# A change to a kernel

A Trainium2 kernel in Tile. Each change is traced through the code before it is run; then its result is given, and at the end why.

## The inputs

From the reference program:

~~~python
D_MODEL = 1024
BATCH = 1
SEQ = 1024
DEPTH = 2
CHUNK = 64
Q_BLOCK = 128
HEAD_DIM = 64
A_HEADS = 4
A_VDIM = 2 * HEAD_DIM
B_HEADS = 8
B_LEFT_CHUNKS = 8
REL_CLIP = 128
C_HEADS = 4
C_QK_DIM = 64
C_V_DIM = 128
D_CHUNK = 128
D_GROUPS = 4
D_WIDTH = 512
D_FF = -(-(8 * D_MODEL) // (3 * 256)) * 256
A_W = A_HEADS * A_VDIM
B_W = B_HEADS * HEAD_DIM
C_W = C_HEADS * C_V_DIM
C_QK_W = C_HEADS * C_QK_DIM
IN_EVEN = 3 * A_W + 3 * B_W
IN_ODD = 2 * C_QK_W + 2 * C_W + 2 * D_WIDTH
MIX_EVEN = A_W + B_W
MIX_ODD = C_W + D_WIDTH
N_EVEN = (DEPTH + 1) // 2
N_ODD = DEPTH // 2
ALPHA = (2.0 * DEPTH) ** 0.25
BETA = (8.0 * DEPTH) ** -0.25
LN_EPS = 1e-5
NEG_INF = -1e30
kernel_name = 'hybrid_streaming_diffattn_band_retnet_sgu'
_first_inputs = setup_inputs
_narrow_inputs = setup_inputs
~~~

The reference program's inputs, by name, type and shape:

~~~text
x: float32 [1, 1024, 1024]
w_in_even: float32 [1, 1024, 3072]
lam_q1: float32 [1, 64]
lam_k1: float32 [1, 64]
lam_q2: float32 [1, 64]
lam_k2: float32 [1, 64]
diff_subln_g: float32 [1, 128]
rel_bias: float32 [1, 8, 257]
w_out_even: float32 [1, 1024, 1024]
w_in_odd: float32 [1, 1024, 2560]
ret_gn_g: float32 [1, 512]
ret_gn_b: float32 [1, 512]
sgu_ln_g: float32 [1, 512]
sgu_ln_b: float32 [1, 512]
sgu_w: float32 [1, 4, 128, 128]
sgu_b: float32 [1, 4, 128]
w_out_odd: float32 [1, 1024, 1024]
ln_mix_g: float32 [2, 1024]
ln_mix_b: float32 [2, 1024]
ffn_w_gate: float32 [2, 1024, 2816]
ffn_w_up: float32 [2, 1024, 2816]
ffn_w_down: float32 [2, 2816, 1024]
ln_ffn_g: float32 [2, 1024]
ln_ffn_b: float32 [2, 1024]
~~~

## The kernel

This version passes the check below. Parts that the changes do not touch are left out, as marked.

~~~python
import math
from contextlib import ExitStack
import numpy as np
import concourse.bass as bass
import concourse.tile as tile
from concourse import mybir
from concourse.masks import make_identity
from concourse._compat import with_exitstack
F32 = mybir.dt.float32
F32R = mybir.dt.float32r
AF = mybir.ActivationFunctionType
ALU = mybir.AluOpType
PSUM = bass.MemoryType.PSUM
DRAM = bass.MemoryType.DRAM
P = 128
D = 1024
KT = D // P
SEQ = 1024
NB = SEQ // P
DEPTH = 2
D_FF = 2816
ALPHA = (2.0 * DEPTH) ** 0.25
LAM_INIT = 0.8 - 0.6 * math.exp(0.0)
EPS = 1e-5
AHEAD = 2
NEG = -1e30
PASSES = ((0, 0), (0, 1), (1, 0))
# ... lines 28 to 34 left out
):
    nc = tc.nc
    V, A, G, T, S = nc.vector, nc.scalar, nc.gpsimd, nc.tensor, nc.sync
    const = ctx.enter_context(tc.tile_pool(name="const", bufs=1))
    xpool = ctx.enter_context(tc.tile_pool(name="xpool", bufs=4))
    wpool = ctx.enter_context(tc.tile_pool(name="wpool", bufs=8))
    rpool = ctx.enter_context(tc.tile_pool(name="rpool", bufs=3))
    small = ctx.enter_context(tc.tile_pool(name="small", bufs=4))
    dpool = ctx.enter_context(tc.tile_pool(name="dpool", bufs=1, space=DRAM))
    mmp = ctx.enter_context(tc.tile_pool(name="mmp", bufs=2, space=PSUM))
    ident = const.tile([P, P], F32, name="ident")
    make_identity(nc, ident)
    nident = const.tile([P, P], F32R, name="nident")
    V.tensor_scalar_mul(nident, ident, -1.0)
    nhalf = const.tile([P, 4], F32, name="nhalf")
    V.memset(nhalf, -0.5)
    def mm_tile(name):
        return mmp.tile([P, 512], F32, tag="mm", name=name)
    def split(dst, src):
        A.copy(dst[:, 0], src)
        V.tensor_sub(dst[:, 1], src, dst[:, 0].bitcast(F32))
    more_w, more_r = [], []
    turn = [0, 0]
    def w_unit(name, base=False):
        n = 8 + (more_w[-1][1] if more_w else 0)
        i = 0 if base else turn[0] % n
        turn[0] += not base
        return (wpool if i < 8 else more_w[-1][0]).tile([P, 2, 512], F32R, tag="w", name=f"w_{name}")
    def raw_tile(name):
        i = turn[1] % (3 + (more_r[-1][1] if more_r else 0))
        turn[1] += 1
        return (rpool if i < 3 else more_r[-1][0]).tile([P, 1024], F32, tag="raw", name=name)
    def load_raw(view, name):
        raw = raw_tile(f"raw_{name}")
        if len(view.shape) == 3:
            a, b = view.shape[1:]
            S.dma_start(raw[:, :a * b].rearrange("p (a b) -> p a b", a=a), view)
        else:
            S.dma_start(raw[:, :view.shape[1]], view)
        return raw
    def load_w(view, name, pick=None):
        raw = load_raw(view, name)
        r = []
        for i in (0, 1):
            w = (pick or w_unit)(f"{name}_{i}")
            split(w, raw[:, i * 512:(i + 1) * 512])
            r.append(w)
        return r
    def col_w(dram, c0, name):
        return load_w(dram[:, c0:c0 + P].rearrange("(k p) f -> p k f", p=P), name)
    def col2_w(dram, c0, name, pick=None):
        r = []
        for i in (0, 1):
            r += load_w(dram[512 * i:512 * i + 512, c0:c0 + 256].rearrange("(k p) f -> p k f", p=P), f"{name}_{i}", pick)
        return r
    def gemm_T(ps, w, xh):
        n = 0
        for k in range(KT):
            for a, b in PASSES:
                T.matmul(ps, w[k // 4][:, a, (k % 4) * P:(k % 4 + 1) * P], xh[k // 4][:, k % 4, b, :],
                         start=n == 0, stop=n == 3 * KT - 1)
                n += 1
            if k < KT - 1:
                yield 0.65
    def gemm_R(ps, ws, xh, b4):
        n = 0
        for k in range(KT):
            for a, b in PASSES:
                T.matmul(ps, xh[k // 4][:, k % 4, a, b4 * P:(b4 + 1) * P],
                         ws[k // 2][:, b, (k % 2) * 256:(k % 2) * 256 + 256], start=n == 0, stop=n == 3 * KT - 1)
                n += 1
            if k < KT - 1:
                yield 0.33
    def run(gen):
        for _ in gen:
            pass
    def x_tile(name, pool=None, tag="xT"):
        return (pool or xpool).tile([P, 4, 2, 512], F32R, tag=tag, name=name)
    def new_x(name):
        return [[x_tile(f"{name}_{h}{c}") for c in (0, 1)] for h in (0, 1)]
    def row_to_x(row, xt, b4, tpool, name, tag="tr", pe=False):
        ps = tpool.tile([P, 4, P], F32, tag=tag, name=f"xt_{name}")
        for j in range(4):
            T.matmul(ps[:, j], row[:, j * P:(j + 1) * P], ident, start=j == 0, stop=j == 3, is_transpose=True,
                     skip_group_check=True)
        sl = slice(b4 * P, (b4 + 1) * P)
        A.copy(xt[:, :, 0, sl], ps)
        if pe:
            T.matmul(ps, nident, xt[:, :, 0, sl], start=False, stop=True, skip_group_check=True)
            A.copy(xt[:, :, 1, sl], ps)
        else:
            V.tensor_sub(xt[:, :, 1, sl], ps, xt[:, :, 0, sl].bitcast(F32))
    def ln_stats(src, n, name, st=None):
        s0, st = st, small.tile([P, n, 6], F32, tag="st", name=f"st_{name}")
        if s0 is not None:
            V.tensor_copy(st[:, 0], s0)
        for j in range(s0 is not None, n):
            V.bn_stats(st[:, j], src[:, j * 512:(j + 1) * 512])
        mv = small.tile([P, 2], F32, tag="mv", name=f"mv_{name}")
        V.bn_aggr(mv, st.rearrange("p a b -> p (a b)"))
        rstd = small.tile([P, 1], F32, tag="rstd", name=f"rstd_{name}")
        V.tensor_scalar_add(rstd, mv[:, 1:2], EPS)
        G.tensor_tensor(rstd, rstd, nhalf[:, 0:1], op=ALU.pow)
        return mv, rstd
    def layer_norm(row, gb, n, name, act=False, st=None):
        mv, rstd = ln_stats(row, n, name, st)
        if act:
            nm = small.tile([P, 1], F32, tag="c", name=f"nm_{name}")
            V.scalar_tensor_tensor(nm, mv[:, 0:1], -1.0, rstd, op0=ALU.mult, op1=ALU.mult)
            A.activation(row, row, AF.Identity, bias=nm, scale=rstd)
            V.tensor_mul(row, row, gb[0])
            G.tensor_add(row, row, gb[1])
        else:
            V.scalar_tensor_tensor(row, row, mv[:, 0:1], gb[0], op0=ALU.subtract, op1=ALU.mult)
            V.scalar_tensor_tensor(row, row, rstd, gb[1], op0=ALU.mult, op1=ALU.add)
    def load_gb(pool, g, b, n, name):
        r = []
        for i, a in enumerate((g, b)):
            t = pool.tile([P, n], F32, tag=f"gb{i}_{n}", name=f"gb{i}_{name}")
            S.dma_start(t, a.partition_broadcast(P))
            r.append(t)
        return r
    class OutProj:
        def __init__(self, dram, res, name):
            self.dram, self.res, self.name, self.y = dram, res, name, [None, None]
            self.xo, self.w = [[], []], [[], []]
            self.o_rows = dpool.tile([KT, P, SEQ], F32, name=f"o_rows_{name}")
            self.kept = {}
        def take(self, k, h, o):
            if k < KT - 1:
                S.dma_start(self.o_rows[k, :, h * 512:(h + 1) * 512], o)
            else:
                self.kept[h] = o
        def split_o(self, c, h):
            xo = x_tile(f"xo_{self.name}_{h}{c}")
            self.xo[h].append(xo)
            sl = slice(h * 512, (h + 1) * 512)
            for k in (4 * c, 4 * c + 2):
                z = k % 4
# ... lines 174 to 180 left out
        def weights(self, c, nh):
            sl = slice(nh * 512, (nh + 1) * 512)
            for k in (4 * c, 4 * c + 2):
                self.w[c].append(load_w(self.dram[k * P:(k + 2) * P, sl].rearrange("(k p) f -> p k f", p=P),
                                        f"{self.name}{k}{nh}"))
        def product(self, c, nh, h, b4):
            ps = mm_tile(f"po_{self.name}")
            n = 0
            for k in range(4):
                for a, b in PASSES:
                    T.matmul(ps, self.xo[h][c][:, k, a, b4 * P:(b4 + 1) * P], self.w[c][2 * nh + k // 2][k % 2][:, b],
                             start=n == 0, stop=n == 11)
                    n += 1
                if k < 3:
                    yield 0.65
            return ps
        def first(self):
            for nh in (0, 1):
                self.weights(0, nh)
            for h in (0, 1):
                self.split_o(0, h)
            self.part = [xpool.tile([P, 4, 1024], F32, tag="xT", name=f"part_{self.name}_{h}") for h in (0, 1)]
            for nh in (0, 1):
                sl = slice(nh * 512, (nh + 1) * 512)
                for h in (0, 1):
                    for b4 in range(4):
                        if b4 % 2 == 0:
                            xr = load_raw(self.res(4 * h + b4, sl), f"xr_{self.name}_{h}{b4}{nh}")
                        ps = yield from self.product(0, nh, h, b4)
                        V.scalar_tensor_tensor(self.part[h][:, b4, sl], xr[:, (b4 % 2) * 512:(b4 % 2 + 1) * 512], ALPHA, ps,
                                               op0=ALU.mult, op1=ALU.add)
                        yield 0.65
                    if nh == 1 and h == 0 and 0 in self.kept:
                        self.split_o(1, 0)
                if nh == 0:
                    self.weights(1, 0)
        def middle(self):
            self.weights(1, 1)
            for h in (0, 1)[len(self.xo[0]) - 1:]:
                self.split_o(1, h)
        def second(self, h, b4):
            for nh in (0, 1):
                sl = slice(nh * 512, (nh + 1) * 512)
                ps = yield from self.product(1, nh, h, b4)
                V.tensor_add(self.y[h][:, b4, sl], ps, self.part[h][:, b4, sl])
                yield 0.65
    def even_mixer():
        with ExitStack() as st:
            vp = st.enter_context(tc.tile_pool(name="e_v", bufs=11))
            qp = st.enter_context(tc.tile_pool(name="e_qk", bufs=2))
            op_ = st.enter_context(tc.tile_pool(name="e_o", bufs=2))
            sp = st.enter_context(tc.tile_pool(name="e_s", bufs=2 * AHEAD + 2))
            bp = st.enter_context(tc.tile_pool(name="e_bias", bufs=2))
            tp = st.enter_context(tc.tile_pool(name="e_t", bufs=6))
            cp = st.enter_context(tc.tile_pool(name="e_c", bufs=1))
            scp = st.enter_context(tc.tile_pool(name="e_ps", bufs=3, space=PSUM))
            trp = st.enter_context(tc.tile_pool(name="e_tr", bufs=2, space=PSUM))
            pvp = st.enter_context(tc.tile_pool(name="e_pv", bufs=1, space=PSUM))
            xT = new_x("x0")
            def load_row(t):
                row = sp.tile([P, 1024], F32, tag="s", name=f"x_{t}") if t < 6 else raw_tile(f"x_{t}")
                S.dma_start(row, x[0, t * P:(t + 1) * P, :])
                return row
            def transposed_row(t, row):
                for c in (0, 1):
                    ps = scp.tile([P, 4, P], F32, tag="sc", name=f"xps_{t}_{c}")
                    for k in range(4):
                        T.transpose(ps[:, k], row[:, (4 * c + k) * P:(4 * c + k + 1) * P], ident)
                    sl = slice((t % 4) * P, (t % 4 + 1) * P)
                    xh = xT[t // 4][c]
                    A.copy(xh[:, :, 0, sl], ps)
                    V.tensor_sub(xh[:, :, 1, sl], ps, xh[:, :, 0, sl].bitcast(F32))
            op = OutProj(w_out_even[0], lambda t, sl: x[0, t * P:(t + 2) * P, sl].rearrange("(a p) f -> p a f", p=P), "e")
            w_in = w_in_even[0]
            qks, vts, loaded = {}, {}, {}
            seq = [(n, u) for u in range(8) for n in ("qk" if u % 2 else "qkv")]
            def weights(n, u):
                at = seq.index((n, u))
                for m, z in seq[at:at + 2]:
                    if (m, z) not in loaded:
                        qc = 128 * z if z < 4 else 1536 + 128 * (z - 4)
                        vc = (1024 if z < 4 else 2560) + 256 * ((z % 4) // 2)
                        loaded[m, z] = col2_w(w_in, vc, f"v{z}") if m == "v" else \
                            col_w(w_in, qc + (512 if m == "k" else 0), f"{m}{z}")
                return loaded[n, u]
            def project(u):
                k2 = qp.tile([P, 2, SEQ], F32R, tag="k", name=f"k_{u}")
                q2 = [None, None]
                qks[u] = q2, k2
                def product(nm, h):
                    ps = mm_tile(f"{nm}ps")
                    yield from gemm_T(ps, weights(nm, u), xT[h])
                    sl = slice(h * 512, (h + 1) * 512)
                    if nm == "q":
                        q = q2[h] = qp.tile([P, 3, 512], F32R, tag="q", name=f"q_{u}_{h}", bufs=3)
                    for m in (0, 1):
                        own, other = slice(m * 64, (m + 1) * 64), slice(64 - m * 64, 128 - m * 64)
                        hi, lo = (q[own, m], q[own, 2]) if nm == "q" else (k2[own, m, sl], k2[other, m, sl])
                        A.copy(hi, ps[own])
                        V.tensor_sub(lo, ps[own], hi.bitcast(F32))
                        if nm == "q":
                            S.dma_start(q[other, m].bitcast(F32), hi.bitcast(F32))
                    yield 0.65
                def values(ts):
                    ws = weights("v", u)
                    vt = vts.setdefault(u // 2, [])
                    for t in ts:
                        ps = mm_tile("vps")
                        yield from gemm_R(ps[:, :256], ws, xT[t // 4], t % 4)
                        if u < 4:
                            if t % 2 == 0:
                                two = vp.tile([P, 2, 256], F32, tag="v", name=f"v_{u}_{t}")
                            vt.append(two[:, t % 2])
                            A.copy(vt[t], ps[:, :256])
                        else:
                            vt.append(vp.tile([P, 2, 256], F32R, tag="v", name=f"v_{u}_{t}"))
                            split(vt[t], ps[:, :256])
                        yield 0.33
                for h in (0, 1):
                    for nm in "qk":
                        yield from product(nm, h)
                    if u % 2 == 0:
                        yield from values(range(4 * h, 4 * h + 4))
            biases, oTu = {}, {}
            def begin(u):
                if u < 4:
                    bias = biases[u] = bp.tile([P, 1280], F32, tag="bias", name=f"ab_{u}")
                    S.dma_start(bias[:, :1024], c_alibi[u])
                    V.memset(bias[0:64, 960:1024], 8 * NEG)
                    return
                bias = biases[u] = bp.tile([P, 2, 640], F32, tag="bias", name=f"bb_{u}")
                for m in (0, 1):
                    hd = 2 * (u - 4) + m
                    rv = tp.tile([P, 256], F32, tag="rv", name=f"rv_{hd}", bufs=1)
                    row = rel_ext[hd]
                    S.dma_start(rv, bass.AP(tensor=row.tensor, offset=row.offset + 1, ap=[[1, P], [1, 256]]))
                    bt = bias[:, m]
                    clip = small.tile([P, 1], F32, tag="clip", name=f"clip_{hd}")
                    S.dma_start(clip, row[256:257].partition_broadcast(P))
                    V.tensor_scalar_mul(bt[:, 384:640], rv[:, ::-1], 8.0)
                    V.tensor_scalar_mul(bt[:, 0:384], clip.broadcast_to([P, 384]), 8.0)
                    V.memset(bt[0:64, 576:640], 8 * NEG)
                    V.memset(bt[64:128, 0:64], 8 * NEG)
            class Block:
                def __init__(self, u, i):
                    self.u, self.i, self.a = u, i, u < 4
                    self.j0 = 0 if self.a else max(0, i - 4)
                    self.nb = i + 1 - self.j0
                    self.L = self.nb * P
                    self.nm = f"{u}_{i}"
                    step = 4 if self.a else 2
                    self.groups = [(g, min(step, self.nb - g)) for g in range(0, self.nb, step)]
                    self.t_p, self.t_v = (0.107, 0.22) if self.a else (0.214, 0.32)
                    self.cuts = [self.L] if self.L <= 512 else [384, 256] if self.L == 640 else [512, self.L - 512]
                    self.cost_s = 4 * sum(max(n / 2400, 0.1) for n in self.cuts)
                    self.cost_p = self.nb * (self.t_p + self.t_v) + 0.11
                def scores(self):
                    u, i, L = self.u, self.i, self.L
                    if i == 0:
                        begin(u)
                    q2, k2 = qks[u]
                    self.mx = small.tile([P, 2], F32, tag="mx", name=f"mx_{self.nm}")
                    self.sm = small.tile([P, 2], F32, tag="sm", name=f"sm_{self.nm}")
                    self.s = [sp.tile([P, 1024], F32, tag="s", name=f"s_{self.nm}_{m}") for m in (0, 1)]
                    m2 = small.tile([P, 2, 2], F32, tag="m2", name=f"m2_{self.nm}")
                    q, qb = q2[i // 4], slice(i % 4 * P, i % 4 * P + P)
                    at = 0
                    for c, n in enumerate(self.cuts):
                        kb = slice(self.j0 * P + at, self.j0 * P + at + n)
                        sc = [scp.tile([P, 512], F32, tag="sc", name=f"sc_{self.nm}_{m}_{c}") for m in (0, 1)]
                        for m in (0, 1):
                            T.matmul(sc[m][:, :n], q[:, m, qb], k2[:, m, kb], start=True, stop=False)
                        yield 2 * n / 2400
                        for m in (0, 1):
                            r = slice(m * 64, (m + 1) * 64)
                            T.matmul(sc[m][:, :n], q[r, 2, qb], k2[r, m, kb], start=False, stop=True)
                        for m in (0, 1):
                            bias = biases[u][:, 1024 - L + at:1024 - L + at + n] if self.a else \
                                biases[u][:, m, 640 - L + at:640 - L + at + n]
                            V.tensor_tensor_reduce(out=self.s[m][:, at:at + n], in0=sc[m][:, :n], in1=bias, scale=1.0,
                                                   scalar=-3.0e38, op0=ALU.add, op1=ALU.max, accum_out=m2[:, m, c:c + 1])
                        at += n
                        if c + 1 < len(self.cuts):
                            yield 2 * n / 2400
                    nc_ = len(self.cuts)
                    for m in (0, 1):
                        s = self.s[m]
                        V.scalar_tensor_tensor(self.mx[:, m:m + 1], m2[:, m, 0:1], m2[:, m, nc_ - 1:nc_], eighth,
                                               op0=ALU.max, op1=ALU.mult)
                        A.activation(s[:, :L], s[:, :L], AF.Exp, bias=self.mx[:, m:m + 1], scale=0.125,
                                     accum_out=self.sm[:, m:m + 1])
                    self.rs = small.tile([P, 2], F32, tag="rs", name=f"rs_{self.nm}")
                    V.reciprocal(self.rs, self.sm)
                    if self.a:
                        c = small.tile([P, 1], F32, tag="c", name=f"c_{self.nm}")
                        V.scalar_tensor_tensor(c, self.sm[:, 0:1], nlam, self.rs[:, 1:2], op0=ALU.mult, op1=ALU.mult)
                        V.scalar_tensor_tensor(self.s[0][:, :L], self.s[1][:, :L], c, self.s[0][:, :L],
                                               op0=ALU.mult, op1=ALU.add)
                    else:
                        A.activation(self.s[0][:, :L], self.s[0][:, :L], AF.Copy, scale=self.rs[:, 0:1])
                        V.tensor_scalar_mul(self.s[1][:, :L], self.s[1][:, :L], self.rs[:, 1:2])
                    yield 2 * n / 2400
                def transposes(self, z):
                    g, n = self.groups[z]
                    ps = trp.tile([P, 4, P], F32, tag="tr", name=f"pt_{self.nm}_{z}")
# ... lines 386 to 389 left out
                            at += 1
                    if not self.a:
                        hi, lo = (tp.tile([P, 4, P], F32R, tag="pt", name=f"pts_{self.nm}_{z}{b}") for b in (0, 1))
                        A.copy(hi[:, :at], ps[:, :at])
                        V.tensor_sub(lo[:, :at], ps[:, :at], hi[:, :at].bitcast(F32))
                        return hi, lo
                    pt = tp.tile([P, 4, P], F32, tag="pt", name=f"pts_{self.nm}_{z}")
                    if z % 2:
                        V.tensor_copy(pt[:, :at], ps[:, :at])
                    else:
                        A.copy(pt[:, :at], ps[:, :at])
                    return pt
                def weighted(self, z, pt):
                    g, n = self.groups[z]
                    if z == 0:
                        self.o = pvp.tile([P, 2, P], F32, tag="pv", name=f"pv_{self.nm}")
                    c0 = (self.u % 2) * P
                    for j in range(n):
                        v = vts[self.u // 2][self.j0 + g + j]
                        first, end = g + j == 0, g + j == self.nb - 1
                        if self.a:
                            T.matmul(self.o[:, 0], pt[:, j], v[:, c0:c0 + P], start=first, stop=end)
                        else:
                            for n, (a, b) in enumerate(PASSES):
                                T.matmul(self.o, v[:, a, c0:c0 + P], pt[b][:, 2 * j:2 * j + 2], start=first and n == 0, stop=end and n == 2)
                def scale(self):
                    osb = self.osb = tp.tile([P, P], F32, tag="osb", name=f"osb_{self.nm}")
                    o, rs = self.o[:, 0], self.rs
                    sq = small.tile([P, 1], F32, tag="sq", name=f"sq_{self.nm}")
                    A.activation(osb, o, AF.Square, scale=rs[:, 0:1], accum_out=sq)
                    V.tensor_scalar(sq, sq, 1.0 / P, EPS, op0=ALU.mult, op1=ALU.add)
                    G.tensor_tensor(sq, sq, nhalf[:, 0:1], op=ALU.pow)
                    V.tensor_scalar(osb, o, rs[:, 0:1], sq, op0=ALU.mult, op1=ALU.mult)
                def dst(self):
                    if self.i % 4 == 0:
                        oTu[self.u, self.i // 4] = op_.tile([P, 512], F32, tag="oT", name=f"oT_{self.nm}")
                    at = self.i % 4 * P
                    return oTu[self.u, self.i // 4][:, at:at + P]
                def taken(self):
                    if self.i % 4 == 3:
                        op.take(self.u, self.i // 4, oTu[self.u, self.i // 4])
                def out(self):
                    ps = trp.tile([P, P], F32, tag="tr", name=f"ot_{self.nm}")
                    T.transpose(ps, self.osb, ident)
                    V.tensor_scalar_mul(self.dst(), ps, g8)
                    self.taken()
                def evacuate(self):
                    dst = self.dst()
                    for m in (0, 1):
                        r = slice(m * 64, (m + 1) * 64)
                        V.tensor_copy(dst[r], self.o[r, m])
                    self.taken()
                def values(self, last):
                    G_ = len(self.groups)
                    pts = []
                    lag = 1 if self.a else 2
                    for z in range(G_ + lag):
                        if z < G_:
                            pts.append(self.transposes(z))
                            yield self.t_p * self.groups[z][1]
                        if z == G_ // 2 and last is not None and last.a:
                            last.out()
                            yield 0.107
                        if z >= lag:
                            self.weighted(z - lag, pts[z - lag])
                            yield self.t_v * self.groups[z - lag][1]
                    if self.a:
                        self.scale()
                    else:
                        self.evacuate()
            rows = [load_row(t) for t in range(4)]
            weights("q", 0)
            rows += [load_row(t) for t in range(4, NB)]
            for t in range(4):
                transposed_row(t, rows[t])
            def projections():
                for u in range(8):
                    yield from project(u)
                yield from op.first()
            fill = projections()
            due = {5: 4, 8: 5, 11: 6, 13: 7}
            for n in range(16):
                next(fill)
                if n in due:
                    transposed_row(due[n], rows[due[n]])
            lv = tp.tile([P, 4, 64], F32, tag="rv", name="lv", bufs=1)
            for j, a in enumerate((lam_q1, lam_k1, lam_q2, lam_k2)):
                S.dma_start(lv[:, j], a[0].partition_broadcast(P))
            ld = cp.tile([P, 2], F32, name="ld")
            for j in (0, 1):
                V.tensor_tensor_reduce(out=lv[:, 2 * j], in0=lv[:, 2 * j], in1=lv[:, 2 * j + 1], scale=1.0, scalar=0.0,
                                       op0=ALU.mult, op1=ALU.add, accum_out=ld[:, j:j + 1])
            A.activation(ld, ld, AF.Exp)
            nlam = cp.tile([P, 1], F32, name="nlam")
            V.tensor_sub(nlam, ld[:, 1:2], ld[:, 0:1])
            V.tensor_scalar_add(nlam, nlam, -LAM_INIT)
            g8 = cp.tile([P, 1], F32, name="g8")
            S.dma_start(g8, diff_subln_g.rearrange("a p -> p a"))
            V.tensor_scalar_mul(g8, g8, 1.0 - LAM_INIT)
            eighth = cp.tile([P, 1], F32, name="eighth")
            V.memset(eighth, -0.125)
            blocks = [Block(u, i) for u in range(8) for i in range(NB)]
            N = len(blocks)
            S_ = N + AHEAD
            main = [(blocks[t].cost_s if t < N else 0) + (blocks[t - AHEAD].cost_p if t >= AHEAD else 0) for t in range(S_)]
            due, total = [], 0.0
            for u in range(8):
                for h in (0, 1):
                    total += 10.4
                    due.append((total, 8 * u + 4 * h - 2))
                    if u % 2 == 0:
                        total += 10.6
                        due.append((total, 8 * u + 4 * h + AHEAD - 1))
            due.append((total + 38, S_ - 1))
            due = [d for d in due if d[1] >= 0]
            done, owed = 10.4, 0.0
            def emit(gens, rate):
                nonlocal owed, done
                while gens:
                    for g in list(gens):
                        cost = next(g, None)
                        if cost is None:
                            while g in gens:
                                gens.remove(g)
                            continue
                        owed += cost * rate
                        while owed > 0:
                            c = next(fill, 1e9)
                            owed -= c
                            done += c
            for t in range(S_):
                s = blocks[t] if t < N else None
                p = blocks[t - AHEAD] if 0 <= t - AHEAD < N else None
                q = blocks[t - AHEAD - 1] if 0 <= t - AHEAD - 1 < N else None
                level = max((w - done + sum(main[t:d + 1])) / (d + 1 - t) for w, d in due if d >= t)
                rate = max(level - main[t], 0) / main[t]
                v, s = [p.values(q)] if p else [], [s.scores()] * (1 if s.a else 2) if s else []
                emit(v + s, rate)
            run(fill)
            op.middle()
            return op
    def odd_mixer(xT, zw0, res):
        with ExitStack() as st:
            p2 = st.enter_context(tc.tile_pool(name="o_2", bufs=2))
            cp = st.enter_context(tc.tile_pool(name="o_c", bufs=1))
            p1 = st.enter_context(tc.tile_pool(name="o_1", bufs=1))
            smp = st.enter_context(tc.tile_pool(name="o_ps", bufs=4, space=PSUM))
            trp = st.enter_context(tc.tile_pool(name="o_tr", bufs=2, space=PSUM))
            w_in = w_in_odd[0]
            op = OutProj(w_out_odd[0], res, "o")
            op_ = st.enter_context(tc.tile_pool(name="o_o", bufs=2))
            decay = cp.tile([P, 4, P], F32, name="decay")
            S.dma_start(decay, c_decay)
            qdec = cp.tile([P, 2, P], F32, name="qdec")
            S.dma_start(qdec, c_qdec)
            kdec = cp.tile([P, 4], F32, name="kdec")
            S.dma_start(kdec, c_kdec)
            gng = cp.tile([P, 4], F32, name="gng")
            S.dma_start(gng, ret_gn_g[0].rearrange("(h p) -> p h", p=P))
            gnb = cp.tile([P, 4], F32, name="gnb")
            S.dma_start(gnb, ret_gn_b[0].rearrange("(h p) -> p h", p=P))
            lngb = load_gb(cp, sgu_ln_g[0], sgu_ln_b[0], 512, "sgu")
            bsb = cp.tile([P, 4, P], F32, name="bsb")
            S.dma_start(bsb, sgu_b[0].partition_broadcast(P))
            wsr = p2.tile([P, 4, P], F32, tag="tmp", name="wsr")
# ... lines 555 to 557 left out
            wsT = cp.tile([P, 4, P], F32, name="wsT")
            zv = p1.tile([P, NB, 512], F32, name="zv")
            def ws_transposed():
                ps = trp.tile([P, 4, P], F32, tag="tr", name="wsps")
                for g in range(4):
                    T.transpose(ps[:, g], wsr[:, g], ident)
                A.copy(wsT, ps)
                yield 0.44
# ... lines 566 to 578 left out
            def proj_T(c0, name, evac):
                w = col_w(w_in, c0, name)
                for h in (0, 1):
                    ps = mm_tile(f"{name}ps")
                    yield from gemm_T(ps, w, xT[h])
                    evac(ps, slice(h * 512, (h + 1) * 512))
                    yield 0.65
            class Retention:
                def __init__(self, p):
                    self.p = p
                def qkv(self):
                    p = self.p
                    qT = self.qT = p2.tile([P, SEQ], F32, tag="qT", name=f"oq_{p}")
                    kT = self.kT = p2.tile([P, SEQ], F32, tag="kT", name=f"ok_{p}")
                    yield from proj_T(p * P, f"oq{p}", lambda ps, sl: A.copy(qT[:, sl], ps))
                    yield from proj_T(256 + p * P, f"ok{p}", lambda ps, sl: A.copy(kT[:, sl], ps))
                    self.qd = p2.tile([P, NB, P], F32, tag="qd", name=f"qd_{p}")
                    V.tensor_mul(self.qd, qT.rearrange("p (c l) -> p c l", c=NB),
                                 qdec[:, p:p + 1, :].broadcast_to([P, NB, P]))
                    v = self.v = p2.tile([P, NB, 256], F32, tag="v", name=f"ov_{p}")
# ... lines 599 to 604 left out
                def gates(self):
                    gt = self.gt = p1.tile([P, 2, SEQ], F32, tag="gt", name=f"og_{self.p}")
                    for z in (0, 1):
                        yield from proj_T(1024 + (2 * self.p + z) * P, f"og{self.p}{z}",
                                          lambda ps, sl, z=z: A.activation(gt[:, z, sl], ps, AF.Silu))
                def states(self):
                    p = self.p
                    kr = p1.tile([P, NB, P], F32, tag="kr", name=f"kr_{p}")
                    for g in (0, 1):
                        ps = trp.tile([P, 4, P], F32, tag="tr", name=f"krps_{p}")
# ... lines 615 to 620 left out
                    sts = self.sts = p1.tile([P, NB, P], F32, tag="sts", name=f"sts_{p}")
                    V.memset(sts[:, 0], 0.0)
                    for c in range(NB - 1):
                        ps = smp.tile([P, 2, P], F32, tag="sm", name=f"kv_{p}_{c}")
                        T.matmul(ps.rearrange("p a b -> p (a b)"), kr[:, c], self.v[:, c], start=True, stop=True)
                        for z in (0, 1):
                            r = slice(z * 64, (z + 1) * 64)
                            V.scalar_tensor_tensor(sts[r, c + 1], sts[r, c], (1.0 - 2.0 ** (-5.0 - (2 * p + z))) ** P,
                                                   ps[r, z], op0=ALU.mult, op1=ALU.add)
                        yield 0.3
                def scores(self, i):
                    z, c4 = i % 2, 4 * (i // 2)
                    h, r = 2 * self.p + z, slice(z * 64, (z + 1) * 64)
                    nm = f"{self.p}_{i}"
                    ps = smp.tile([P, 4, P], F32, tag="sm", name=f"rs_{nm}")
                    for e in range(4):
                        sl = slice((c4 + e) * P, (c4 + e + 1) * P)
                        T.matmul(ps[:, e], self.kT[r, sl], self.qT[r, sl], start=True, stop=True)
                    sT = self.sT[i] = p2.tile([P, 4, P], F32, tag="sT", name=f"sT_{nm}")
                    V.tensor_mul(sT, ps, decay[:, h:h + 1, :].broadcast_to([P, 4, P]))
                def values(self, i):
                    z, c4 = i % 2, 4 * (i // 2)
                    r = slice(z * 64, (z + 1) * 64)
                    nm = f"{self.p}_{i}"
                    po = smp.tile([P, 4, P], F32, tag="sm", name=f"ro_{nm}")
                    for e in range(4):
                        c = c4 + e
                        T.matmul(po[:, e], self.sT[i][:, e], self.v[:, c, z * P:(z + 1) * P], start=True, stop=False)
                        T.matmul(po[:, e], self.qd[r, c], self.sts[r, c], start=False, stop=True)
                    mv = small.tile([P, 4, 2], F32, tag="mv4", name=f"mv4_{nm}")
                    for e in range(4):
                        s6 = small.tile([P, 6], F32, tag="s6", name=f"s6_{nm}_{e}")
                        V.bn_stats(s6, po[:, e])
                        V.bn_aggr(mv[:, e], s6)
                    rstd = small.tile([P, 4], F32, tag="rstd4", name=f"rstd4_{nm}")
                    V.tensor_scalar_add(rstd, mv[:, :, 1], EPS)
                    G.tensor_tensor(rstd, rstd, nhalf, op=ALU.pow)
                    orow = self.orow[i] = p2.tile([P, 4, P], F32, tag="orow", name=f"orow_{nm}")
                    for e in range(4):
                        V.tensor_scalar(orow[:, e], po[:, e], mv[:, e, 0:1], rstd[:, e:e + 1],
                                        op0=ALU.subtract, op1=ALU.mult)
                def out(self, i):
                    z, c4 = i % 2, 4 * (i // 2)
                    h = 2 * self.p + z
                    pt = trp.tile([P, 4, P], F32, tag="tr", name=f"rt_{self.p}_{i}")
                    for e in range(4):
                        T.transpose(pt[:, e], self.orow[i][:, e], ident)
                    sl = slice(c4 * P, (c4 + 4) * P)
                    dst = self.oT[z][:, sl]
                    V.tensor_scalar(dst, pt.rearrange("p a b -> p (a b)"), gng[:, h:h + 1], gnb[:, h:h + 1],
                                    op0=ALU.mult, op1=ALU.add)
                    V.tensor_mul(dst, dst, self.gt[:, z, sl])
                    op.take(h, i // 2, dst)
                def heads(self):
                    self.sT, self.orow = {}, {}
                    yield from self.states()
                    self.oT = [op_.tile([P, SEQ], F32, tag="oT", name=f"oTr_{self.p}{z}") for z in (0, 1)]
# ... lines 678 to 687 left out
            def mix(g):
                uT = uTs[g] = p2.tile([P, SEQ], F32, tag="uT", name=f"uT_{g}")
                yield from proj_T(1536 + g * P, f"u{g}", lambda ps, sl: A.activation(uT[:, sl], ps, AF.Gelu_apprx_tanh))
            def mixed(g):
                oT = op_.tile([P, SEQ], F32, tag="oT", name=f"oTm_{g}")
                for h in (0, 1):
                    ps = smp.tile([P, 4, P], F32, tag="sm", name=f"mix_{g}_{h}")
                    for n in range(4):
                        T.matmul(ps[:, n], zv[:, 4 * h + n, g * P:(g + 1) * P], wsT[:, g], start=True, stop=True)
                    tmp = p2.tile([P, 4, P], F32, tag="tmp", name=f"mixs_{g}_{h}")
                    V.tensor_add(tmp, ps, bsb[:, g:g + 1, :].broadcast_to([P, 4, P]))
                    sl = slice(h * 512, (h + 1) * 512)
                    V.tensor_mul(oT[:, sl], tmp.rearrange("p a b -> p (a b)"), uTs[g][:, sl])
                    op.take(4 + g, h, oT[:, sl])
                    yield 0.85
            def weave(main, fill, rate):
                owed = 0.0
                for gen in main:
                    for cost in gen:
                        owed += cost * rate
                        while owed > 0 and fill:
                            c = next(fill[0], None)
                            if c is None:
                                fill.pop(0)
                            else:
                                owed -= c
                for gen in fill:
                    run(gen)
# ... lines 716 to 726 left out
    def rest(layer, op, ahead=None):
        NF = D_FF // P
        last = ahead is None
        mix_rows = dpool.tile([NB, P, 1024], F32, name=f"mix_rows{layer}")
        NP = NF // 2
        h_ops = dpool.tile([7, NP, P, 512], F32, name=f"h_ops{layer}")
        d_ops = dpool.tile([2, NP, P, 1024], F32, name=f"d_ops{layer}")
        scratch = None if ahead is None else dpool.tile([NB, P, 1024], F32, name="scratch")
        with ExitStack() as st:
            ypool = st.enter_context(tc.tile_pool(name=f"y{layer}", bufs=2))
            y = op.y = [ypool.tile([P, 4, 1024], F32, tag="y", name=f"ym{layer}_{h}") for h in (0, 1)]
            more_r.append((st.enter_context(tc.tile_pool(name=f"fr{layer}", bufs=1)), 1))
            accp = st.enter_context(tc.tile_pool(name=f"facc{layer}", bufs=4, space=PSUM))
            trp = st.enter_context(tc.tile_pool(name=f"ftr{layer}", bufs=2, space=PSUM))
            X = [None] * 8
            def product(ps, w, i, first=True, more=False):
                n = 0
                for k in range(4):
                    for a, b in PASSES:
                        T.matmul(ps, w[:, a, k * P:(k + 1) * P], X[i][:, k, b, :], start=first and n == 0,
                                 stop=n == 11, skip_group_check=more or not first)
                        n += 1
            def kf(t):
                return t.rearrange("p (k f) -> p k f", k=4)
            def operand(src, i, nm):
                u = w_unit(f"{nm}_{i}")
                split(u.rearrange("p z (k f) -> p z k f", k=4), src)
                return u
            def start(dram, p, nm):
                r0, r1 = (kf(load_raw(dram[512 * i:512 * i + 512, 256 * p:256 * p + 256]
                                      .rearrange("(k p) f -> p k f", p=P), f"{nm}_{i}")) for i in (0, 1))
                return r0, r1, operand(r0[:, :, :P], 1, nm), operand(r1[:, :, :P], 2, nm)
            def first_two(m, nm):
                bx = accp.tile([P, 512], F32, tag="acc", name=f"bx_{nm}")
                product(bx, m[2], 1, more=True)
                bz = mm_tile(f"bz_{nm}")
                product(bz, m[3], 2)
                return bx, bz
            def others(m, banks, c, cp, nm):
# ... lines 766 to 770 left out
                s1 = cp.tile([P, 512], F32, tag="s1", name=f"s1_{nm}", bufs=1)
                s2 = cp.tile([P, 512], F32, tag="s2", name=f"s2_{nm}", bufs=1)
# ... lines 773 to 780 left out
                o3 = operand(wa1, 3, nm)
                product(bx, o6, 6, first=False)
                A.copy(c[1], bx)
                bv = mm_tile(f"bv_{nm}")
                product(bv, o4, 4)
                product(bx, o7, 7, first=False)
                A.copy(c[2], bx)
                bw = accp.tile([P, 512], F32, tag="acc", name=f"bw_{nm}")
                product(bw, o5, 5, more=True)
                V.tensor_add(c[3], bw, c[2])
                V.tensor_sub(c[2], c[2], bv)
                product(bw, o3, 3, first=False)
                V.tensor_add(c[1], bw, c[1])
            def down_ops(p):
                r = [load_raw(ffn_w_down[layer][(2 * p + i) * P:(2 * p + i + 1) * P, :], f"dr{layer}_{p}_{i}") for i in (0, 1)]
                wa0, wb0, wa1, wb1 = r[0][:, :512], r[0][:, 512:], r[1][:, :512], r[1][:, 512:]
                V.tensor_add(wb1, wb0, wb1)
                V.tensor_sub(wb0, wa0, wb0)
                V.tensor_sub(wa0, wb1, wa0)
                V.tensor_sub(wa1, wa1, wa0)
                for i in (0, 1):
                    S.dma_start(d_ops[i, p], r[i])
            wg, wu = ffn_w_gate[layer], ffn_w_up[layer]
            with ExitStack() as sa:
                tpool = sa.enter_context(tc.tile_pool(name=f"fT{layer}", bufs=3))
                cp = sa.enter_context(tc.tile_pool(name=f"fc{layer}", bufs=1))
                with ExitStack() as sl:
                    gp = sl.enter_context(tc.tile_pool(name=f"fg{layer}", bufs=1))
                    tr = sl.enter_context(tc.tile_pool(name=f"ftr_{layer}", bufs=2))
                    gb = load_gb(gp, ln_mix_g[layer], ln_mix_b[layer], 1024, f"mix{layer}")
                    X[1], X[2], X[6] = (x_tile(f"xs{layer}_{i}", tpool, "T") for i in (1, 2, 6))
                    for h in (0, 1):
                        for b4 in range(4):
# ... lines 814 to 821 left out
                            if h == 0:
                                row_to_x(row[:, :512], X[1], b4, trp, nm + "a", pe=True)
                                row_to_x(row[:, 512:], X[2], b4, trp, nm + "b", pe=True)
                                if b4 == 3:
                                    X[4], X[7] = x_tile(f"xs{layer}_4"), x_tile(f"xs{layer}_7")
                            else:
                                t1, t4 = y[0][:, b4, :512], y[0][:, b4, 512:]
                                V.tensor_sub(t1, row[:, :512], t1)
                                t2 = tr.tile([P, 512], F32, tag="t2", name=f"t2_{nm}")
                                V.tensor_sub(t2, row[:, 512:], t1)
                                V.tensor_sub(t4, t2, t4)
                                t3 = tr.tile([P, 512], F32, tag="t3", name=f"t3_{nm}")
# ... lines 834 to 838 left out
                    for b4 in range(4):
                        row_to_x(y[0][:, b4, :512], X[5], b4, accp, f"m{layer}{b4}d", "acc", pe=True)
                    for b4 in range(4):
                        row_to_x(y[1][:, b4, 512:], X[3], b4, trp, f"m{layer}{b4}c", pe=True)
                with ExitStack() as sl:
                    cp2 = sl.enter_context(tc.tile_pool(name=f"fcc{layer}", bufs=1))
                    more_w.append((sl.enter_context(tc.tile_pool(name=f"fw{layer}", bufs=4)), 4))
                    for p in range(NF // 2):
                        c0 = (cp2 if p % 2 else cp).tile([P, 2, 512], F32, tag="c0", name=f"c0_{layer}_{p}")
                        cy = ypool.tile([P, 6, 512], F32, tag="y", name=f"cy_{layer}_{p}")
# ... lines 849 to 871 left out
            with ExitStack() as sl:
                hp = sl.enter_context(tc.tile_pool(name=f"fh{layer}", bufs=11))
                gp = sl.enter_context(tc.tile_pool(name=f"fgg{layer}", bufs=1))
                more_w.append((sl.enter_context(tc.tile_pool(name=f"fww{layer}", bufs=6)), 6))
                gb = load_gb(gp, ln_ffn_g[layer], ln_ffn_b[layer], 1024, f"ffn{layer}")
                y = [ypool.tile([P, 4, 1024], F32, tag="y", name=f"yf_{layer}_{h}") for h in (0, 1)]
                wd = ffn_w_down[layer].rearrange("(q k p) f -> q k p f", k=2, p=P)
                ca, cb = slice(0, 512), slice(512, 1024)
                d_src = {1: wd[:, 0, :, ca], 2: wd[:, 1, :, ca], 4: wd[:, 1, :, cb], 6: d_ops[0][:, :, ca],
                         7: d_ops[0][:, :, cb], 3: d_ops[1][:, :, ca], 5: d_ops[1][:, :, cb]}
                st0 = {}
                def rows_done(h, b4):
                    yt = y[h][:, b4]
                    t = 4 * h + b4
                    layer_norm(yt, gb, 2, f"f{layer}{h}{b4}", act=h == 1, st=None if h else st0[b4])
                    if last:
                        S.dma_start(out[0, t * P:(t + 1) * P, :], yt)
                    else:
                        S.dma_start(scratch[t], yt)
                def transposed(h, b4):
                    for c in (0, 1) if not last else ():
                        row_to_x(y[h][:, b4, c * 512:(c + 1) * 512], xn[h][c], b4, trp, f"f{layer}{h}{b4}{c}", pe=h == 1)
                def sum_up(i, b4, ps):
                    def first(h, c):
                        yt = y[h][:, b4, c]
                        V.scalar_tensor_tensor(yt, yt, ALPHA, ps, op0=ALU.mult, op1=ALU.add)
                    def more(h, c, op=V.tensor_add):
                        yt = y[h][:, b4, c]
                        op(yt, yt, ps)
# ... lines 901 to 911 left out
                    elif i == 2:
                        more(0, ca)
                        st0[b4] = small.tile([P, 6], F32, tag="s6", name=f"st0_{layer}_{b4}")
# ... lines 915 to 922 left out
                for i in (1, 5, 6, 3, 7, 2, 4):
# ... lines 924 to 932 left out
                    for q in range(0, NP, 2):
# ... lines 934 to 936 left out
                        for j in range(n):
                            ht = spare.pop() if spare else hp.tile([P, 2, 512], F32R, tag="h", name=f"h{layer}_{i}_{q + j}")
# ... lines 939 to 945 left out
                    if fresh:
                        bank[side] = [accp.tile([P, 512], F32, tag="acc", name=f"pd_{layer}_{i}_{b4}") if side else
                                      mm_tile(f"pd_{layer}_{i}_{b4}") if b4 < 2 else
                                      trp.tile([P, 512], F32, tag="tr", name=f"pd_{layer}_{i}_{b4}") for b4 in range(4)]
# ... lines 950 to 952 left out
                    def part(k, b4):
                        for n, (a, b) in enumerate(PASSES):
                            T.matmul(bank[side][b4], hs[k][:, a, b4 * P:(b4 + 1) * P], ds[k][:, b],
                                     start=fresh and k == 0 and n == 0, stop=k == NP - 1 and n == 2, skip_group_check=True)
                    if end:
                        for b4 in range(4):
# ... lines 959 to 975 left out
    with tc.manual_schedule(engines={mybir.EngineType.PE}):
        op = even_mixer()
    zw0 = lambda: col2_w(w_in_odd[0], 2048, "zv0", lambda name: w_unit(name, base=True))
    xn, zw0, scratch = rest(0, op, zw0)
    with tc.manual_schedule(engines={mybir.EngineType.PE}):
        op = odd_mixer(xn, zw0, lambda t, sl: scratch[t:t + 2, :, sl].rearrange("a p f -> p a f"))
    rest(1, op)
_INS = ['x', 'w_in_even', 'lam_q1', 'lam_k1', 'lam_q2', 'lam_k2', 'diff_subln_g', 'rel_bias', 'w_out_even',
        'w_in_odd', 'ret_gn_g', 'ret_gn_b', 'sgu_ln_g', 'sgu_ln_b', 'sgu_w', 'sgu_b', 'w_out_odd',
        'ln_mix_g', 'ln_mix_b', 'ffn_w_gate', 'ffn_w_up', 'ffn_w_down', 'ln_ffn_g', 'ln_ffn_b']
_OUTS = [((1, 1024, 1024), 'float32')]
def _constants():
    a, c = np.arange(P)[:, None], np.arange(SEQ)[None, :]
    dist = np.abs(SEQ - P + a - c).astype(np.float64)
    alibi = np.stack([-8.0 * 2.0 ** (-8.0 * h / 4) * dist for h in range(1, 5)]).astype(np.float32)
    lg = np.log(1.0 - 2.0 ** (-5.0 - np.arange(4, dtype=np.float64)))
    m, l = np.arange(P)[:, None], np.arange(P)[None, :]
    decay = np.stack([np.where(l >= m, np.exp(g * np.maximum(l - m, 0)), 0.0) * 0.125 for g in lg], 1)
    qdec = np.stack([np.repeat(np.exp(lg[2 * p:2 * p + 2, None] * (np.arange(P)[None, :] + 1.0)), 64, 0) for p in (0, 1)], 1)
    kdec = np.stack([np.exp(g * (P - 1.0 - np.arange(P))) * 0.125 for g in lg], 1)
    return {'c_alibi': alibi, 'c_decay': decay.astype(np.float32), 'c_qdec': qdec.astype(np.float32),
            'c_kdec': kdec.astype(np.float32)}
def kernel(**inputs):
    import concourse.bacc as _bacc
    from concourse.bass_utils import run_bass_kernel_spmd as _run
    nc = _bacc.Bacc("TRN2", target_bir_lowering=False, num_devices=1, dynamic_dma_scratch_size=1024)
    given = {n: np.ascontiguousarray(inputs[n]) for n in _INS}
    given['rel_bias'] = np.ascontiguousarray(given['rel_bias'][0][:, np.minimum(np.arange(384), 256)])
    given.update(_constants())
    arrays, args = {}, []
    for name, a in given.items():
        arrays[f"in_{name}_dram"] = a
        args.append(nc.dram_tensor(f"in_{name}_dram", a.shape, mybir.dt.from_np(a.dtype), kind="ExternalInput").ap())
    for i, (shape, dtype) in enumerate(_OUTS):
        dt = mybir.dt.from_np(np.dtype(dtype))
        args.append(nc.dram_tensor(f"out_{i}_dram", shape, dt, kind="ExternalOutput").ap())
    with tile.TileContext(nc, schedule_with_timeline_sim=True) as tc:
        tile_trunk(tc, *args)
    r = _run(nc, [arrays], core_ids=[0])
    return r.results[0]["out_0_dram"]
~~~

## The check

Each version is built for the chip and then run in the instruction-level simulator with its race detector on. The run must end, and the outputs must be finite and agree with the reference within bounds. A version can fail by a data race, a semaphore race, a deadlock, NaN or inf, wrong values, a read of memory that it has not written, or a refusal by the build. The simulator fills memory that was never written with NaN and refuses most reads of bytes that still belong to an earlier tile. Tile gives a tile its slot at its first write; tiles of one tag take their slots in the order in which the code first writes them, while other ready work may be reordered; a deadlock over slots is found when the kernel is built. The race detector takes semaphore waits and drains, with what follows from them, as order. Queue order serves between TensorE's matmuls and transposes, except in the row-tile case below; on another engine it does not order a compute instruction's write after an earlier compute instruction's read, whatever the distance. It also counts as data races, when nothing orders them, two engines on one PSUM bank and 32-partition quadrant, reads included; two matmuls from different row tiles of one tiling mode into one bank and quadrant; and two Pool instructions in which different Q7 cores both read or both write the same 16 partitions, the cores being counted from each operand's start partition. A wait on an engine's compute instruction covers its earlier compute instructions. Most reads of SBUF or PSUM bytes last written under another tensor's name are refused, padding included.

## Change 1, to the kernel above

~~~diff
--- before.py
+++ after.py
@@ -226,7 +226,7 @@
                 yield 0.65
     def even_mixer():
         with ExitStack() as st:
-            vp = st.enter_context(tc.tile_pool(name="e_v", bufs=11))
+            vp = st.enter_context(tc.tile_pool(name="e_v", bufs=10))
             qp = st.enter_context(tc.tile_pool(name="e_qk", bufs=2))
             op_ = st.enter_context(tc.tile_pool(name="e_o", bufs=2))
             sp = st.enter_context(tc.tile_pool(name="e_s", bufs=2 * AHEAD + 2))
@@ -272,14 +272,15 @@
                     yield from gemm_T(ps, weights(nm, u), xT[h])
                     sl = slice(h * 512, (h + 1) * 512)
                     if nm == "q":
-                        q = q2[h] = qp.tile([P, 3, 512], F32R, tag="q", name=f"q_{u}_{h}", bufs=3)
+                        q = q2[h] = qp.tile([P, 4, 512], F32R, tag="q", name=f"q_{u}_{h}", bufs=3)
                     for m in (0, 1):
                         own, other = slice(m * 64, (m + 1) * 64), slice(64 - m * 64, 128 - m * 64)
-                        hi, lo = (q[own, m], q[own, 2]) if nm == "q" else (k2[own, m, sl], k2[other, m, sl])
+                        hi, lo = (q[own, m], q[own, 2 + m]) if nm == "q" else (k2[own, m, sl], k2[other, m, sl])
                         A.copy(hi, ps[own])
                         V.tensor_sub(lo, ps[own], hi.bitcast(F32))
                         if nm == "q":
                             S.dma_start(q[other, m].bitcast(F32), hi.bitcast(F32))
+                            G.memset(q[other, 2 + m].bitcast(F32), 0.0)
                     yield 0.65
                 def values(ts):
                     ws = weights("v", u)
@@ -315,7 +316,7 @@
                     row = rel_ext[hd]
                     S.dma_start(rv, bass.AP(tensor=row.tensor, offset=row.offset + 1, ap=[[1, P], [1, 256]]))
                     bt = bias[:, m]
-                    clip = small.tile([P, 1], F32, tag="clip", name=f"clip_{hd}")
+                    clip = small.tile([P, 1], F32, tag="clip", name=f"clip_{hd}", bufs=1)
                     S.dma_start(clip, row[256:257].partition_broadcast(P))
                     V.tensor_scalar_mul(bt[:, 384:640], rv[:, ::-1], 8.0)
                     V.tensor_scalar_mul(bt[:, 0:384], clip.broadcast_to([P, 384]), 8.0)
@@ -352,8 +353,7 @@
                             T.matmul(sc[m][:, :n], q[:, m, qb], k2[:, m, kb], start=True, stop=False)
                         yield 2 * n / 2400
                         for m in (0, 1):
-                            r = slice(m * 64, (m + 1) * 64)
-                            T.matmul(sc[m][:, :n], q[r, 2, qb], k2[r, m, kb], start=False, stop=True)
+                            T.matmul(sc[m][:, :n], q[:, 2 + m, qb], k2[:, m, kb], start=False, stop=True)
                         for m in (0, 1):
                             bias = biases[u][:, 1024 - L + at:1024 - L + at + n] if self.a else \
                                 biases[u][:, m, 640 - L + at:640 - L + at + n]
@@ -413,7 +413,7 @@
                             for n, (a, b) in enumerate(PASSES):
                                 T.matmul(self.o, v[:, a, c0:c0 + P], pt[b][:, 2 * j:2 * j + 2], start=first and n == 0, stop=end and n == 2)
                 def scale(self):
-                    osb = self.osb = tp.tile([P, P], F32, tag="osb", name=f"osb_{self.nm}")
+                    osb = self.osb = tp.tile([P, P], F32, tag="osb", name=f"osb_{self.nm}", bufs=2)
                     o, rs = self.o[:, 0], self.rs
                     sq = small.tile([P, 1], F32, tag="sq", name=f"sq_{self.nm}")
                     A.activation(osb, o, AF.Square, scale=rs[:, 0:1], accum_out=sq)
~~~

### Trace

1. The hunks, in order.
 - `vp` goes from `bufs=11` to `bufs=10`: pool `e_v`, tag "v", 2048 bytes a slot.
 - The q tile goes from `[P, 3, 512]` to `[P, 4, 512]`, `bufs=3`. The low part moves from `q[own, 2]` to `q[own, 2 + m]`, and `G.memset(q[other, 2 + m].bitcast(F32), 0.0)` is added.
 - `clip` gets `bufs=1`.
 - The second scores matmul reads `q[:, 2 + m, qb]` and `k2[:, m, kb]` over 128 partitions; `r` goes.
 - `osb` gets `bufs=2`.

2. Is the new product right? For m=0, own is 0:64. `q[0:64, 2]` holds q_lo and `q[64:128, 2]` holds 0; `k2[0:64, 0]` holds k_hi and `k2[64:128, 0]` holds k_lo. The sum is q_lo·k_hi + 0·k_lo. For m=1 the halves swap, with plane 3. k_lo is finite and written by `V.tensor_sub(lo, ps[own], ...)` for both h. At i<4, `kb` ends at (i+1)·128 ≤ 512, so only the first half is read. All four planes have both halves written before the read. Values hold.

3. Does space hold? Bytes per partition, small tiles padded to 32:
 - Outer pools: const 1056, xpool 65536, wpool 32768, rpool 12288. `small` has thirteen tags, "st" at 64 bytes and the rest at 32: 1792 before, 1696 with `clip` at one slot. Sum 113344.
 - Mixer: v 20480, k 16384, q 3·8192 = 24576, oT 4096, s 24576, bias 10240, pt 12288, rv 1024, osb 1024, constants 128. Sum 114816.
 - Total 228160. Active space is 229376, less the 1024 of `dynamic_dma_scratch_size`: 228352. It fits with at most 192 bytes to spare on the printed tiles.

4. Is the memset legal and ordered? It writes SBUF on Pool, with SBUF permitted. Its bytes are disjoint from the A, V and DMA writes of the same q tile. The matmul reading plane 2+m waits for it through the tile's dependencies. It starts at partition 64 for m=0, so by the check's counting cores 0 to 3 write 64..127, where the full-height `G.tensor_tensor(sq, ...)` uses cores 4 to 7. Unit u+1's memset may precede a pow of unit u, and PE waits for that memset only at unit u+1's scores. Whether this pair can race is left open here; it would show only in a run, after the build.

5. `clip`, one slot: each use is a DMA, then one V read, then the next hd. V's read depends on nothing later, so the cycle closes. `osb`, two slots: block p's `osb` is read by `last.out()` one step later, while block p+1's `scale()` comes after that `out()`. Two live tiles suffice.

6. Can ten v slots deadlock? PE order is fixed by `tc.manual_schedule(engines={mybir.EngineType.PE})`. Units 0 and 2 write 4 tiles each (`two` holds two t); units 4 and 6 write 8 each.
 - v_0 and v_2 use 8 slots; v_4_0 and v_4_1 use the last two; v_4_2..5 need v_0, finished by block 15 at step 17.
 - v_4_6 and v_4_7 need v_2_0 and v_2_2, read until block 31 at step 33.
 - v_6_0 and v_6_1 take the last v_2 slots. v_6_2 needs a v_4 slot. v_4_0 is last read by the block with u=5, i=4 (`j0 = max(0, i - 4)` = 0), block 44, whose `weighted` is emitted in step 46; the other v_4 tiles are freed later.
 With eleven slots it was v_6_3 that needed v_4_0.

7. When does PE block on this? `mmp` has two slots: v_6_2 takes one, v_6_3 the other, then the q product of u=6, h=1 needs the slot of v_6_2. Its first matmul waits for `split(vt[t], ps[:, :256])`, which waits for the v slot. In fill cost, even units are 2·(10.4+10.56) = 41.92 and odd ones 20.8. Units 0 to 5 total 188.16; q and k for h=0 bring 198.56; four values bring 209.12. So PE blocks at fill position 209.1. With eleven slots, PE blocked no earlier than after the q product, at 209.1+5.2 = 214.3.

8. Where is the fill at step 46? Main costs: an A unit is 8.05 for scores + 12.65 for values = 20.7; a B unit is 6.59 + 16.9 = 23.5; total 176.8. The due entry (52.4, 6) gives done ≈ 52.4 after step 6, with main 11.8 spent. From there the final entry (251.2+38 = 289.2, step 65) is the largest level: (236.8+165)/59 ≈ 6.81 a step. The entry (240.8, 54) gives only about 6.68.
 - Main through step 45: scores 43.25, values of blocks 0..43 73.3, sum 116.5.
 - Nominal done after step 45: 64.2 + 39·6.81 − 116.5 ≈ 213.3.

9. Correction to step 8: the generators yield slightly less than `main`. A 128-wide cut yields 0.213 against 0.4, and `cost_p` has 0.11 that B blocks after the first do not yield. Summing these shortfalls over steps 7..45, less the catching up by `level`, leaves a lag near 2 to 3. Done after step 45 is therefore about 210.5 to 211. In step 46, `values` of block 44 yields three times before `self.weighted(0, ...)`, interleaved with scores: about 2.3 of cost at rate ≈ 0.77, hence 1.8 more fill. The fill stands near 212 to 213 before v_4_0's last read.

10. Comparison: 212 to 213 is below 214.3, so eleven slots clear, agreeing with the passing kernel. It is above 209.1, so with ten slots the q product of u=6, h=1 precedes block 44's `weighted` in PE order. The cycle is: that q matmul waits for v_6_2's PSUM slot, its release for v_6_2's copies, those for v_4_0's slot, that for block 44's `weighted`, and that stands behind the q matmul on PE. Reordering ACT or VectorE cannot break it.

11. The earlier squeeze at v_4_6: its PSUM slot is needed again at about 167.4, while the fill after step 33 is at most 164.5. Block 31 is done in step 33, so that point clears.

12. Weighing: the scores algebra and the printed space hold. The Pool pair of step 4 is left open and needs a run. The v-slot cycle lies in the fixed PE order, with a margin of about 3 cost units, and is met while building. The forecast is a deadlock over the `e_v` slots.

Verdict before the run: it deadlocks (chance of passing: 10 in 100).

### Result

The version deadlocked.

~~~text
DeadlockException: Deadlock detected!
Tile rv_7_5328 (needed by I-5329, InstDMACopy from kernel.py::317) is waiting for a slot of tag 'rv' of pool 'e_t' (bufs=1); all of that tag's slots are held by rv_6_5320.
Tile clip_7_5330 (needed by I-5331, InstDMACopy from kernel.py::320) is waiting for a slot of tag 'clip' of pool 'small' (bufs=1); all of that tag's slots are held by clip_6_5322.
Tile w_q7_0_4106 (needed by I-4107, InstTensorCopy from kernel.py::54) is waiting for a slot of tag 'w' of pool 'wpool' (bufs=8); all of that tag's slots are held by w_k6_0_3912, w_k6_1_3915, w_q6_0_3474, w_q6_1_3477, w_v6_0_0_4027, w_v6_0_1_4030, w_v6_1_0_4035, w_v6_1_1_4038.
Tile raw_e20_5413 (needed by I-5414, InstDMACopy from kernel.py::71) is waiting for a slot of tag 'raw' of pool 'rpool' (bufs=3); all of that tag's slots are held by raw_e00_5405, raw_k7_4907, raw_q7_4104.
Tile bb_7_5319 (needed by I-5324, InstTensorScalarPtr from kernel.py::321) is waiting for a slot of tag 'bias' of pool 'e_bias' (bufs=2); all of that tag's slots are held by bb_5_3840, bb_6_4590.
Tile v_6_2_4287 (needed by I-4288, InstTensorCopy from kernel.py::54) is waiting for a slot of tag 'v' of pool 'e_v' (bufs=10); all of that tag's slots are held by v_4_0_2744, v_4_1_2787, v_4_2_2835, v_4_3_2902, v_4_4_3206, v_4_5_3283, v_4_6_3337, v_4_7_3377, v_6_0_4170, v_6_1_4216.
Tile qps_4370 (needed by I-4371, InstMatmult from kernel.py::94) is waiting for a slot of tag 'mm' of pool 'mmp' (bufs=2); all of that tag's slots are held by vps_4219, vps_4290.
If the tiles on a line above must be live at the same time, raise bufs= for their tag or give some of them another tag.
  line 1012, in kernel: with tile.TileContext(nc, schedule_with_timeline_sim=True) as tc:
~~~

## Trying a fix

Steps 6 and 10 found it: `v_6_2_4287` lacks an `e_v` slot among ten, and `qps_4370` waits behind `vps_4290`. The eleventh slot must return; one of six "pt" slots pays its 2048 bytes. Step 4's Pool pair goes by moving the memset to VectorE.

~~~diff
--- before.py
+++ after.py
@@ -227,10 +227,10 @@
     def even_mixer():
         with ExitStack() as st:
-            vp = st.enter_context(tc.tile_pool(name="e_v", bufs=10))
+            vp = st.enter_context(tc.tile_pool(name="e_v", bufs=11))
             qp = st.enter_context(tc.tile_pool(name="e_qk", bufs=2))
             op_ = st.enter_context(tc.tile_pool(name="e_o", bufs=2))
             sp = st.enter_context(tc.tile_pool(name="e_s", bufs=2 * AHEAD + 2))
             bp = st.enter_context(tc.tile_pool(name="e_bias", bufs=2))
-            tp = st.enter_context(tc.tile_pool(name="e_t", bufs=6))
+            tp = st.enter_context(tc.tile_pool(name="e_t", bufs=5))
             cp = st.enter_context(tc.tile_pool(name="e_c", bufs=1))
             scp = st.enter_context(tc.tile_pool(name="e_ps", bufs=3, space=PSUM))
@@ -281,5 +281,5 @@
                         if nm == "q":
                             S.dma_start(q[other, m].bitcast(F32), hi.bitcast(F32))
-                            G.memset(q[other, 2 + m].bitcast(F32), 0.0)
+                            V.memset(q[other, 2 + m].bitcast(F32), 0.0)
                     yield 0.65
                 def values(ts):
~~~

Eleven v slots restore the passing kernel's count under the same PE order. Five "pt" slots close no cycle: the PSUM slot for group z needs the copies of z-2, which at most need group z-4 weighted, already issued. The printed space stays at 228160 bytes. `V.memset` removes the Pool writes starting at partition 64. Left-out lines and a race hidden behind the deadlock remain the risks, both small. Chance of passing: 87 in 100.

The patched version passed the check.

The run confirms that eleven v slots clear the deadlock and that five "pt" slots suffice; it was not made on a chip. One name in the try needs correcting: `vps_4219` is the PSUM tile of v_6_2 and `vps_4290` that of v_6_3, so the slot that `qps_4370` waits for is that of `vps_4219`, as step 10 has it; `vps_4290` only holds the other one. The patch cures the fault for the check and keeps the four-plane q tile, but takes back the cut of `vp` and gives up one "pt" buffer and Pool's share of the zeroing. No run tested the move to `V.memset` alone, so its need is not proven.

## Why change 1 failed

The deciding rule, stated by the message and the check, is that a tile waits for a free slot of its tag; the fixed TensorE order comes from the code. Before the change `bufs=11` protected these lines: v_6_3, not v_6_2, was the tile that needed v_4_0, so the block fell later, late enough to clear.

On a chip. The build stops while the instructions are being ordered, so no program exists and nothing reaches a chip.

The trace in hindsight. The forecast was right, by the right cause. Steps 6, 7 and 10 decided it.

Step 9 is false in "about 2.3 of cost": the yields before the first `weighted` are 1.07 from `values` and 1.07 from `scores`, 2.14 in all. At rate 0.77 that is about 1.65, not "1.8 more fill". The fill stands near 212.2 to 212.7, still between 209.1 and 214.3. Its "lag near 2 to 3" was an estimate. Step 8 is false in "8.05 for scores": `cost_s` over the eight blocks of an A unit sums to 7.87, so the unit is 20.5, the total 176.0, main through step 6 11.6, the scores through step 45 42.5 and their sum with the values 115.8. These errors nearly cancel, and the nominal fill after step 45 stays near 213.4.

The Pool pair of step 4 remains untested, since the patched version moves the memset to VectorE. That version has the same printed total as step 3 and was built, so the total fits; the exact spare bytes are not settled.

To carry over. When a change lowers `bufs` of a tag whose tiles outlive several blocks, find which tile now needs which older slot, and check that in the fixed TensorE order the last reader of that slot comes before the matmul that the stalled evacuation blocks.
